# A change to a kernel

A Trainium2 kernel in Tile. Each change is traced through the code before it is run; then its result is given, and at the end why.

## The inputs

From the reference program:

~~~python
D_MODEL = 1024
BATCH = 1
SEQ = 512
DEPTH = 2
HALF = D_MODEL // 2
HGRN_HEADS = 4
HGRN_DIM = HALF // HGRN_HEADS
HGRN_CHUNK = 64
FOX_HEADS = 8
FOX_DIM = HALF // FOX_HEADS
LRU_WIDTH = HALF
LRU_BLOCKS = 8
LRU_BLOCK_DIM = LRU_WIDTH // LRU_BLOCKS
LRU_C = 8.0
CONV_WIDTH = 4
SB_HEADS = 8
SB_DIM = HALF // SB_HEADS
Q_BLOCK = 128
D_FF = -(-8 * D_MODEL // (3 * 256)) * 256
N_EVEN = (DEPTH + 1) // 2
N_ODD = DEPTH // 2
ALPHA = (2 * DEPTH) ** 0.25
BETA = (8 * DEPTH) ** -0.25
EVEN_IN = 7 * HALF + FOX_HEADS
ODD_IN = 2 * LRU_WIDTH + 3 * HALF
EPS = 1e-5
MLA_HEADS = 4
MLA_Q_LORA = 384
MLA_KV_LORA = 256
MLA_NOPE_DIM = 128
MLA_ROPE_DIM = 64
MLA_V_DIM = 128
MLA_WIDTH = MLA_HEADS * MLA_V_DIM
ROPE_THETA = 10000.0
MLSTM_HEADS = 4
MLSTM_HEAD_DIM = 64
MLSTM_WIDTH = MLSTM_HEADS * MLSTM_HEAD_DIM
MLSTM_CONV = 5
MLSTM_CHUNK = 64
FNET_GROUPS = 4
FNET_GROUP_DIM = 64
FNET_WIDTH = FNET_GROUPS * FNET_GROUP_DIM
MIX_WIDTH = MLA_WIDTH + MLSTM_WIDTH + FNET_WIDTH
def setup_inputs(seed=0):
    out = dict(first_inputs(seed))
    for name, value in second_inputs(seed + 1).items():
        if name != "x":
            out[name + "_2"] = value
    return out
def setup_inputs(seed=0):
    import zlib
    import numpy as np
    out = dict(_drawn_inputs(seed))
    spreads = {}
    factors = {'ev_fox_bf': 200.0,
     'hgrn_lb': 5.236,
     'ev_hgrn_norm_g': 8.0,
     'od_conv_b': 2.778,
     'od_gate_a_b': 8.0,
     'od_gate_x_b': 8.0,
     'ffn1_norm_2': 4.626,
     'mix_norm_2': 2.941,
     'mla_q_norm_2': 8.0,
     'mla_kv_norm_2': 8.0,
     'mlstm_conv_b_2': 3.094,
     'mlstm_i_bias_2': 8.0,
     'mlstm_head_norm_2': 22.623,
     'mlstm_skip_2': 8.0,
     'fnet_b_2': 14.085,
     'ffn2_norm_2': 6.132,
     'ple_gate_norm_2': 27.598,
     'ple_post_norm_2': 19.202,
     'final_norm_2': 21.867}
    for name, (base, spread) in spreads.items():
        noise = np.random.default_rng([zlib.crc32(name.encode()), seed]).standard_normal(out[name].shape)
        drawn = base * np.exp(spread * noise) if base else spread * noise
        out[name] = __import__('jax').numpy.asarray(drawn.astype(out[name].dtype))
    for name, factor in factors.items():
        out[name] = (out[name] * factor).astype(out[name].dtype)
    return out
~~~

## The kernel

This version passes the check below. Parts that the changes do not touch are left out, as marked.

~~~python
from contextlib import ExitStack
from itertools import chain, repeat
import numpy as np
import concourse.bass as bass
import concourse.tile as tile
from concourse import mybir
from concourse._compat import with_exitstack
F32 = mybir.dt.float32
F32R = mybir.dt.float32r
BF16 = mybir.dt.bfloat16
U8 = mybir.dt.uint8
I32 = mybir.dt.int32
# ... lines 13 to 15 left out
S = 512
D = 1024
# ... lines 18 to 22 left out
EPS2 = 1e-6
MAGIC = 12582912.0
LEVELS = (64, 32, 16, 8, 4, 2, 1)
HALF = (slice(0, 256), slice(256, 512))
# ... lines 27 to 127 left out
def pack_smalls(x):
    parts = {}
# ... lines 130 to 141 left out
        parts[n] = _cols(x[n + "_2"])
# ... lines 143 to 150 left out
    return where, np.ascontiguousarray(np.concatenate(list(parts.values()), axis=1))
def pack_blocks(x):
    parts = {"ga": _pair_blocks(x["od_gate_a_w"][0]), "gx": _pair_blocks(x["od_gate_x_w"][0])}
# ... lines 154 to 161 left out
    return where, np.ascontiguousarray(np.concatenate(list(parts.values()), axis=1))
def make_consts():
# ... lines 164 to 199 left out
    sc = 1.0 / np.sqrt(512.0 * 64.0)
# ... lines 201 to 205 left out
class K:
    def __init__(self, ctx, tc, aps, wwhere, swhere, bwhere, cwhere, debug=None):
        self.ctx, self.tc, self.nc = ctx, tc, tc.nc
        self.aps, self.ww, self.sw, self.bw, self.cw = aps, wwhere, swhere, bwhere, cwhere
# ... lines 210 to 214 left out
        self.wraw = P("wraw", 4)
        self.whl = P("whl", 3)
        self.tmp = P("tmp", 1)
        self.small = P("small", 1)
        self.mm = E(tc.tile_pool(name="mm", bufs=3, space=bass.MemoryType.PSUM))
        self.pss = E(tc.tile_pool(name="ps", bufs=2, space=bass.MemoryType.PSUM))
        self.pa = E(tc.tile_pool(name="pa", bufs=2, space=bass.MemoryType.PSUM))
        self.pc = E(tc.tile_pool(name="pc", bufs=1, space=bass.MemoryType.PSUM))
    def sc(self, name, i=0, n=1):
        o, _ = self.sw[name]
        return self.smalls[:, o + i:o + i + n]
    def cn(self, name):
        return self.cts[name]
    def load_consts(self, pool, names):
        o = self.cw[names[0]][0]
        n = sum(self.cw[k][1] for k in names)
        t = self.t("rsrow")[:, :n] if pool is None else pool.tile([128, n], F32, name="c_" + names[0])
        self.nc.gpsimd.dma_start(t, self.aps["consts"][:, o:o + n])
# ... lines 233 to 236 left out
    def as_bf16(self, pool, name):
        src = self.cn(name)
        t = pool.tile([128, src.shape[-1]], BF16, name="b_" + name)
        self.nc.vector.tensor_copy(t, src)
        return t
    def acc(self):
        return self.mm.tile([128, S], F32, tag="mm", name="mm")
    def ps(self, which):
        if which == "m":
            return self.acc()
        pool = {"s": self.pss, "a": self.pa, "c": self.pc}[which]
        return pool.tile([128, S], F32, tag="p" + which, name="p" + which)
    def t(self, tag):
        return self.tmp.tile([128, S], F32, tag=tag, name=tag, bufs=TMP[tag])
    def tap(self, name, ap):
        if self.debug is not None and name in self.debug:
            self.nc.sync.dma_start(self.debug[name], ap)
    def setup(self):
        nc, tc = self.nc, self.tc
        xT = self.aps["x"]
# ... lines 257 to 259 left out
        for cs in HALF:
            for i in range(8):
                nc.scalar.dma_start(self.h[i][:, cs], xT[i * 128:(i + 1) * 128, cs])
        n = self.aps["smalls"].shape[1]
        self.smalls = self.const.tile([128, n], F32, name="smalls")
        nc.scalar.dma_start(self.smalls, self.aps["smalls"])
        self.cts = {}
        self.load_consts(self.const, ["ident", "ca", "cb", "sel2", "selneg", "inv", "sgn"])
        for cs in HALF:
            for i in range(8):
                self.split(self.h[i][:, cs], self.xh[i][:, cs], self.xl[i][:, cs])
        self.ident = self.cn("ident")
        self.ones = self.const.tile([128, 128], F32, name="ones")
        nc.vector.memset(self.ones, 1.0)
        self.onesD = self.const.tile([128, 128], F32, name="onesD")
        nc.vector.memset(self.onesD, 1.0 / D)
# ... lines 276 to 279 left out
    def split(self, src, hi, lo, scale=None):
        nc = self.nc
        if scale is None:
            nc.scalar.copy(hi, src)
            nc.vector.tensor_tensor(lo, src, hi.bitcast(F32), op=ALU.subtract)
        else:
            nc.scalar.activation(hi, src, AF.Copy, scale=scale)
            nc.vector.scalar_tensor_tensor(lo, src, scale, hi.bitcast(F32), op0=ALU.mult, op1=ALU.subtract)
    def stack(self, st, lo, src, dup, scale=None):
        nc = self.nc
        lo = self.t("fh").bitcast(F32R) if lo is None else lo
        for e in range(2):
            r = slice(64 * e, 64 * e + 64)
            if scale is None:
                nc.scalar.copy(st[e][r], src[r])
            else:
                nc.scalar.activation(st[e][r], src[r], AF.Copy, scale=scale)
        for e in range(2):
            r = slice(64 * e, 64 * e + 64)
            if scale is None:
# ... lines 300 to 306 left out
    def wraw_load(self, name, i):
        off, n = self.ww[(name, i)]
        raw = self.wraw.tile([128, 1024], F32, tag="raw", name="raw")
        self.nc.sync.dma_start(raw[:, :n], self.aps["w"][off:off + 128 * n].rearrange("(p n) -> p n", p=128))
        return raw[:, :n]
    def wunit(self, name, i, tiles=None):
        raw = self.wraw_load(name, i)
        return self.wsplit(raw, tiles)
    def wsplit(self, raw, tiles=None):
        n = raw.shape[-1]
        if tiles is None:
            tiles = [self.whl.tile([128, 1024], F32R, tag=t, name=t) for t in ("whi", "wlo")]
        hi, lo = tiles[0][:, :n], tiles[1][:, :n]
        self.nc.scalar.copy(hi, raw)
        self.nc.vector.tensor_tensor(lo, raw, hi.bitcast(F32), op=ALU.subtract)
        return hi, lo
    def products(self, ps, w, xs):
        nc = self.nc
        n = len(xs)
        m = w[0].shape[-1] // n
        for k, (xh, xl) in enumerate(xs):
            wh, wl = (a[:, k * m:(k + 1) * m] for a in w)
            for i, (a, b) in enumerate(((wh, xh), (wh, xl), (wl, xh))):
                nc.tensor.matmul(ps[:m], a, b, start=(k == 0 and i == 0), stop=(k == n - 1 and i == 2))
    def gemm_halves(self, names):
        w = [self.wunit(*n) for n in names]
        ps = [self.acc() for _ in names]
        for cs in HALF:
            xs = [(a[:, cs], b[:, cs]) for a, b in self.xs]
            for a, o in zip(w, ps):
                self.products(o[:, cs], a, xs)
        return ps
    def gemm_steps(self, name, units, rhs, m=128, ps=None):
        nc = self.nc
        ps = self.acc() if ps is None else ps
        n = 3 * len(rhs)
        i = k = 0
        for idx, nk in units:
            hi, lo = self.wunit(name, idx)
# ... lines 346 to 354 left out
    def gemm_v_steps(self, name, nunits, per, width, lhs, first=0):
        nc = self.nc
        share = 512 // width
        banks = [self.acc() if i < 3 else self.ps("c") for i in range(4 // share)]
        ps = [banks[tb // share][:, tb % share * width:(tb % share + 1) * width] for tb in range(4)]
        nk = len(lhs)
        for u in range(nunits):
            hi, lo = self.wunit(name, first + u)
# ... lines 363 to 375 left out
    def finish(steps):
        while True:
            try:
                next(steps)
            except StopIteration as e:
                return e.value
    def gemm(self, *a, **k):
        return self.finish(self.gemm_steps(*a, **k))
    def gemm_v(self, *a, **k):
        return self.finish(self.gemm_v_steps(*a, **k))
    def stack_steps(self, w, name, i, tag, dup, scale=None):
        ps = yield from self.gemm_steps(name, ((i, 8),), self.xs)
# ... lines 388 to 392 left out
        nc.vector.scalar_tensor_tensor(v, v, -0.5, dst, op0=ALU.mult, op1=ALU.mult)
        nc.vector.tensor_tensor(v, v, dst, op=ALU.mult)
        nc.vector.scalar_tensor_tensor(dst, v, 1.5, dst, op0=ALU.add, op1=ALU.mult)
    def rows_from_sq(self, parts, denom, eps, out=None):
        nc = self.nc
        n = parts[0].shape[-1]
        ps = self.ps("c")[:, :n]
        ones = self.onesD if denom == D else self.ones
        for i, q in enumerate(parts):
            nc.tensor.matmul(ps, ones, q, start=(i == 0), stop=(i == len(parts) - 1))
        v = self.t("rsa")[:, :n]
        nc.vector.tensor_scalar(v, ps, 1.0 if denom == D else 1.0 / denom, eps, op0=ALU.mult, op1=ALU.add)
        r = self.t("rsrow")[:, :n] if out is None else out
        self.rsqrt(r, v)
        return r
    def sumsq(self, tiles):
        nc = self.nc
        acc = self.t("sqa")
        for i, x in enumerate(tiles):
            if i == 0:
                nc.scalar.activation(acc, x, AF.Square)
                continue
            sq = self.t("sq")
            nc.scalar.activation(sq, x, AF.Square)
            if i < len(tiles) - 1:
                nc.gpsimd.tensor_tensor(acc, acc, sq, op=ALU.add)
        return [acc, sq]
    def bound(self, ln=None, norm=None, kind="plain", defer=False):
        self.b_ln, self.b_norm, self.b_kind = ln, norm, kind
        self.b_rs, self.b_defer = None, defer
        self.b_s = self.t("ft") if ln is not None else None
        self.b_q = None
    def shift_take(self, m):
        nc = self.nc
        h = self.h
        if m == 1:
            self.b_t = self.t("ft")
        if 1 <= m <= 5:
            nc.gpsimd.tensor_tensor(self.b_t, h[0] if m == 1 else self.b_t, h[m], op=ALU.add)
        if m == 5:
# ... lines 433 to 437 left out
    def take(self, m, half, src, scale=1.0):
        cs = HALF[half]
        x = self.h[m][:, cs]
        self.nc.vector.scalar_tensor_tensor(x, src, scale, x, op0=ALU.mult, op1=ALU.add)
        if self.b_ln is not None:
            if 1 <= m < 7:
                s = self.b_s[:, cs]
                (self.nc.vector if half else self.nc.gpsimd).tensor_tensor(s, self.h[0][:, cs] if m == 1 else s, x, op=ALU.add)
            self.square(m, half)
        else:
            self.square(m, half)
            if not self.b_defer:
                self.operand(m, half)
        if m == 7:
            if self.b_ln is None and self.b_defer:
                for k in (0, 4, 1, 5, 2, 6, 3, 7):
                    self.operand(k, half)
            self.done(half)
    def square(self, m, half):
        nc = self.nc
        cs = HALF[half]
        if m == 0:
            if half == 0:
                self.b_q = self.t("sqa")
            nc.scalar.activation(self.b_q[:, cs], self.h[m][:, cs], AF.Square)
            return
        self.b_last = self.t("sq")[:, cs]
        nc.scalar.activation(self.b_last, self.h[m][:, cs], AF.Square)
        if m < 7:
            nc.gpsimd.tensor_tensor(self.b_q[:, cs], self.b_q[:, cs], self.b_last, op=ALU.add)
    def operand(self, m, half):
        if self.b_kind == "out" or self.b_kind == "seven" and half == 1 and m < 4:
            return
        cs = HALF[half]
        g = None if self.b_norm is None else self.sc(self.b_norm[0], self.b_norm[1] * 8 + m)
        self.split(self.h[m][:, cs], self.xh[m][:, cs], self.xl[m][:, cs], scale=g)
    def done(self, half):
        nc = self.nc
        cs = HALF[half]
        h = self.h
        if self.b_ln is not None:
            mu, sq = self.ps("c")[:, :256], self.ps("s")[:, :256]
            nc.tensor.matmul(mu, self.onesD, self.b_s[:, cs], start=True, stop=False)
            nc.tensor.matmul(sq, self.onesD, self.b_q[:, cs], start=True, stop=False)
            nc.tensor.matmul(mu, self.onesD, h[7][:, cs], start=False, stop=True)
            nc.tensor.matmul(sq, self.onesD, self.b_last, start=False, stop=True)
            mus = self.t("ft")[:, cs]
            nc.scalar.copy(mus, mu)
# ... lines 486 to 489 left out
            r = self.t("fh")[:, cs]
            self.rsqrt(r, v)
            for m in range(8):
# ... lines 493 to 496 left out
                g, b = self.sc("lng", self.b_ln * 8 + m), self.sc("lnb", self.b_ln * 8 + m)
                if self.b_norm is None and not (self.b_kind == "seven" and half == 1 and m < 4):
# ... lines 499 to 502 left out
                else:
                    nc.scalar.activation(x, y, AF.Identity, scale=g, bias=b)
                if self.b_norm is not None:
                    self.operand(m, half)
                    self.square(m, half)
        if self.b_norm is not None:
            if half == 0:
                self.b_rs = self.t("rsrow")
            self.rows_from_sq([self.b_q[:, cs], self.b_last], D, EPS2, out=self.b_rs[:, cs])
        if self.b_kind == "out":
            for m in range(8):
                y = self.t("ft")[:, cs]
                nc.vector.scalar_tensor_tensor(y, h[m][:, cs], self.sc(self.b_norm[0], m), self.b_rs[:, cs], op0=ALU.mult, op1=ALU.mult)
                (nc.sync if m % 2 else nc.scalar).dma_start(self.out[m * 128:(m + 1) * 128, cs], y)
    @property
    def xs(self):
        return list(zip(self.xh, self.xl))
    def out_halves(self, name, xs, nm, tiles, take):
        w = []
        for u in range(8 // nm):
            hi, lo = self.wunit(name, u, tiles(u))
            n = hi.shape[-1] // nm
            w += [(hi[:, k * n:(k + 1) * n], lo[:, k * n:(k + 1) * n]) for k in range(nm)]
        for half in range(2):
            for m in range(8):
                ps = self.acc()[:, :256]
                self.products(ps, w[m], [(a[:, HALF[half]], b[:, HALF[half]]) for a, b in xs])
                take(m, half, ps)
    def seven_operands(self, fp, rest):
        nc = self.nc
        L, R = HALF
        th, tl = [], []
        for j in range(4):
            if self.b_norm is None:
                xa, xb = self.h[j], self.h[j + 4]
            else:
                xa, xb = self.t("fa"), self.t("fa")
                for x, m in ((xa, j), (xb, j + 4)):
                    nc.vector.tensor_scalar(x, self.h[m], self.sc(self.b_norm[0], self.b_norm[1] * 8 + m), None, op0=ALU.mult)
            t1 = self.t("fh")[:, :256]
            tt = fp.tile([128, 3, 256], F32, name="tt", bufs=2)
            nc.vector.tensor_tensor(t1, xa[:, R], xa[:, L], op=ALU.subtract)
            nc.vector.tensor_tensor(tt[:, 0, :], xb[:, R], t1, op=ALU.subtract)
            nc.gpsimd.tensor_tensor(tt[:, 1, :], xb[:, R], xa[:, R], op=ALU.subtract)
            nc.gpsimd.tensor_tensor(tt[:, 2, :], xb[:, L], tt[:, 0, :], op=ALU.subtract)
            self.split(t1, self.xh[j][:, R], self.xl[j][:, R])
            a, b = (rest.tile([128, 3, 256], F32R, name=f"t{n}{j}") for n in "hl")
            self.split(tt, a, b)
            th.append(a)
            tl.append(b)
        part = lambda k0, cs: [(self.xh[k][:, cs], self.xl[k][:, cs]) for k in range(k0, k0 + 4)]
        late = lambda n: [(th[k][:, n, :], tl[k][:, n, :]) for k in range(4)]
        return {1: part(0, L), 2: part(4, L), 3: part(4, R), 5: part(0, R), 6: late(0), 7: late(1), 4: late(2)}
    def pair_steps(self, fp, name, q, x, tag):
# ... lines 557 to 560 left out
        s12, s34 = (fp.tile([128, 1024], F32, tag="sums", name="sums", bufs=2) for _ in range(2))
# ... lines 562 to 568 left out
        w4 = self.wsplit(a22, [fp.tile([128, 512], F32R, name=f"a22{n}", bufs=2) for n in "hl"])
        lo, hi = (lambda w: [a[:, :512] for a in w]), (lambda w: [a[:, 512:] for a in w])
        w = {1: lo(w1), 2: hi(w1), 5: lo(w2), 6: hi(w2), 7: lo(w3), 3: hi(w3), 4: w4}
        L, R = HALF
        o = fp.tile([128, 4, 256], F32, tag=tag, name=tag, bufs=2)
        a, b = self.ps("s"), self.ps("a")
        self.products(a[:, L], w[1], x[1])
        self.products(b[:, L], w[2], x[2])
        yield
        self.products(a[:, R], w[5], x[5])
        cc = self.t("fh").rearrange("p (n c) -> p n c", n=2)
        nc.scalar.copy(cc, a.rearrange("p (n c) -> p n c", n=2))
        self.products(b[:, R], w[6], x[6])
        nc.vector.tensor_tensor(o[:, 0:3:2, :], b.rearrange("p (n c) -> p n c", n=2), cc[:, 0:1, :].to_broadcast([128, 2, 256]), op=ALU.add)
        c = self.ps("s")
        self.products(c[:, L], w[3], x[3])
        self.products(c[:, R], w[7], x[7])
        nc.vector.tensor_tensor(o[:, 1:4:2, :], c.rearrange("p (n c) -> p n c", n=2), o[:, 2:3, :].to_broadcast([128, 2, 256]), op=ALU.add)
        d = self.ps("a")
        self.products(d[:, L], w[4], x[4])
        nc.vector.tensor_tensor(o[:, 2, :], o[:, 3, :], d[:, L], op=ALU.add)
        nc.gpsimd.tensor_tensor(o[:, 1:4:2, :], o[:, 1:4:2, :], cc[:, 1:2, :].to_broadcast([128, 2, 256]), op=ALU.add)
        return o.rearrange("p (m n) c -> p m (n c)", m=2)
    def ffn(self, names, scale, nxt):
        nc, tc = self.nc, self.tc
        g, u, d = names
# ... lines 595 to 601 stand in the diff
                for i in range(n):
                    wh, wl = self.wunit(d, 4 * c + i)
                    for j in range(8 // n):
                        m = i * (8 // n) + j
                        ps = self.acc()
                        cols = slice(j * n * 128, (j + 1) * n * 128)
                        self.products(ps, (wh[:, cols], wl[:, cols]), hidden(c))
                        if nxt.get("ln") is not None:
                            nc.vector.scalar_tensor_tensor(self.h[m], self.h[m], ALPHA if c == 0 else 1.0, ps, op0=ALU.mult, op1=ALU.add)
                        else:
                            nc.vector.scalar_tensor_tensor(self.h[m], ps, scale, self.h[m], op0=ALU.mult, op1=ALU.add)
                        if c == 3 and nxt.get("ln") is not None:
                            self.shift_take(m)
# ... lines 615 to 624 stand in the diff
                    next(su)
                a = self.finish(sg)
                b = self.finish(su)
                if rs is not None:
                    rb = rs.rearrange("p (o c) -> p o c", o=1).to_broadcast([128, 2, 512])
                    nc.gpsimd.tensor_tensor(a, a, rb, op=ALU.mult)
                nc.scalar.activation(a, a, AF.Silu)
                if rs is not None:
                    nc.gpsimd.tensor_tensor(a, a, rb, op=ALU.mult)
                nc.vector.tensor_tensor(b, a, b, op=ALU.mult)
                hh[q], hl[q] = (fp.tile([128, 2, S], F32R, name=f"h{n}", bufs=3) for n in "hl")
                self.split(b, hh[q], hl[q])
                if q == 10:
                    rest.close()
                elif q % 2 == 0 and q:
# ... lines 640 to 642 left out
            wp = rest.enter_context(tc.tile_pool(name="ffnw", bufs=1, side="right"))
            tiles = lambda u: [wp.tile([128, 1024], F32R, name=f"w{n}{u}") for n in "hl"]
            w4, w2 = [], []
            for i in range(4):
                wh, wl = self.wunit(d, 16 + i, tiles(i) if i == 3 else None)
                w4 += [(wh[:, j * 512:(j + 1) * 512], wl[:, j * 512:(j + 1) * 512]) for j in range(2)]
            for i in range(2):
                wh, wl = self.wunit(d, 20 + i, tiles(4 + i))
                w2 += [(wh[:, j * 256:(j + 1) * 256], wl[:, j * 256:(j + 1) * 256]) for j in range(4)]
            for half, cs in enumerate(HALF):
                for m in range(8):
                    ps = self.acc()[:, :256]
                    self.products(ps, w4[m], hidden(4, cs))
                    x = self.h[m][:, cs]
                    nc.vector.scalar_tensor_tensor(x, ps, scale, x, op0=ALU.mult, op1=ALU.add)
                for m in range(8):
                    ps = self.acc()[:, :256]
                    self.products(ps, w2[m], hidden(5, cs))
                    self.take(m, half, ps, scale)
            rest.close()
    def res_add(self, m, ps):
        self.nc.vector.tensor_tensor(self.h[m], self.h[m], ps, op=ALU.add)
    def lower_bounds(self, p, w):
        nc = self.nc
        lb3 = self.sc("lb", 0, 12).rearrange("p (r t) -> p r t", r=3)
# ... lines 668 to 684 left out
    def mixer_even(self, nxt):
        nc, tc = self.nc, self.tc
        with ExitStack() as st:
            p = st.enter_context(tc.tile_pool(name="even", bufs=1))
            w = st.enter_context(tc.tile_pool(name="evenw", bufs=2))
# ... lines 690 to 704 left out
            for hd in range(4):
                ps = fa[hd] if hd < 2 else self.gemm("fa", ((hd, 8),), self.xs)
# ... lines 707 to 714 left out
            for hd in range(4):
                ps = self.gemm("qa", ((hd, 8),), self.xs)
                q = p.tile([128, S], F32, name=f"qT{hd}")
                nc.scalar.copy(q, ps)
                qT.append(q)
            with tc.manual_schedule(engines={mybir.EngineType.PE}):
# ... lines 721 to 725 left out
                def values(name, v):
                    ps = yield from self.gemm_v_steps(name, 4, 2, 512, self.xs)
                    for tb in range(4):
                        nc.scalar.copy(v[:, tb, :], ps[tb])
                def decay():
                    psf = yield from self.gemm_steps("fb", ((0, 8),), self.xs, m=8)
# ... lines 732 to 739 left out
                def gate(hd):
                    ps = yield from self.gemm_steps("ga", ((hd, 8),), self.xs)
                    g = self.t("fa")
                    nc.scalar.activation(g, ps, AF.Silu)
                    o = qT[hd]
                    sq = self.t("sq")
                    nc.scalar.activation(sq, o, AF.Square)
                    r = self.rows_from_sq([sq], 128, EPS1)
                    nc.vector.scalar_tensor_tensor(o, o, self.sc("hng"), r, op0=ALU.mult, op1=ALU.mult)
                    nc.vector.tensor_tensor(o, o, g, op=ALU.mult)
                    self.tap(f"ya{hd}", o)
                def first_out():
                    for hd in range(4):
                        self.split(qT[hd], yh[hd], yl[hd])
                    self.bound(**nxt)
                    for m in range(8):
                        ps = yield from self.gemm_steps("ev_oa", ((m, 4),), self.xs[:4])
# ... lines 757 to 760 left out
                for n, _ in enumerate(chain(values("ia", va), decay(), pair(0), values("vb", vb))):
                    if n % 4 == 3:
                        next(hs, None)
# ... lines 764 to 766 left out
                fill = chain(pair(1), gate(0), pair(2), gate(1), pair(3), gate(2), gate(3), repeat(None, 9), first_out())
                self.finish(self.pipeline(self.fox_steps(w, prep, vb, c3, foxb, yb), 32, 2, hs, fill, 3))
                self.finish(fill)
            for pr in range(4):
                self.split(yb[pr], yh[4 + pr], yl[4 + pr])
        self.second_out("ev_ob", self.xs[4:])
    def second_out(self, name, xs):
        with self.tc.tile_pool(name="tail", bufs=1, side="right") as p:
            self.out_halves(name, xs, 2, lambda u: [p.tile([128, 1024], F32R, name=f"w{n}") for n in "hl"] if u == 3 else None, self.take)
# ... lines 776 to 892 left out
        live = {}
# ... lines 894 to 914 left out
    def transposed(self, pt, x, n):
# ... lines 916 to 919 left out
        nc.scalar.copy(pt[:, :n * 128], tp[:, :n * 128])
# ... lines 921 to 928 left out
    def block_diag(self, pool, name, nt):
# ... lines 930 to 933 left out
        src = self.aps["blocks"]
# ... lines 935 to 937 left out
    def mixer_odd(self, nxt):
        nc, tc = self.nc, self.tc
        with ExitStack() as st:
            p = st.enter_context(tc.tile_pool(name="odd", bufs=1))
            w = st.enter_context(tc.tile_pool(name="oddw", bufs=2))
# ... lines 943 to 947 left out
            lam = self.sc("lam", 0, 4)
# ... lines 949 to 971 left out
            with tc.manual_schedule(engines={mybir.EngineType.PE}):
# ... lines 973 to 977 left out
                def conv(t):
                    ps = xr[t] if t < 2 else (yield from self.gemm_steps("xr", ((t, 8),), self.xs))
                    x = self.t("ft")
                    nc.scalar.copy(x, ps)
                    c = xc[t]
                    nc.vector.tensor_scalar(c, x, self.sc("ocw", 3 * 4 + t), self.sc("ocb", t), op0=ALU.mult, op1=ALU.add)
                    for j in range(3):
                        d = 3 - j
                        nc.vector.scalar_tensor_tensor(c[:, d:], x[:, :S - d], self.sc("ocw", j * 4 + t), c[:, d:], op0=ALU.mult, op1=ALU.add)
                    yield
                def lru():
                    for t in range(4):
                        for bd, bias, o in ((bda, "gab", r_[t]), (bdx, "gxb", i_[t])):
                            ps = self.ps("s")
                            nc.tensor.matmul(ps, bd[:, t, :], xc[t], start=True, stop=True)
                            nc.scalar.activation(o, ps, AF.Sigmoid, bias=self.sc(bias, t))
# ... lines 994 to 998 left out
                    for t in range(4):
                        u = r_[t]
                        dn = self.t("fh")
# ... lines 1002 to 1009 left out
                def values():
                    ps = yield from self.gemm_v_steps("vd", 4, 2, 512, self.xs)
                    for tb in range(4):
                        nc.scalar.copy(vd[:, tb, :], ps[tb])
# ... lines 1014 to 1017 left out
                def gate(t):
                    ps = yield from self.gemm_steps("gr", ((t, 8),), self.xs)
                    nc.scalar.copy(r_[t], ps)
                def first_out():
# ... lines 1022 to 1025 left out
                    for t in range(4):
                        self.split(a_[t], yh[t], yl[t])
                    yield from repeat(None, 12)
                    self.bound(**nxt)
                    for m in range(8):
                        ps = yield from self.gemm_steps("od_oa", ((m, 4),), self.xs[:4])
# ... lines 1032 to 1036 left out
                side = lru()
                for n, _ in enumerate(chain(pair(0), values())):
                    if n % 4 == 3:
                        next(side, None)
                for _ in side:
                    pass
                yd = [p.tile([128, S], F32, tag=f"xc{t}", name=f"yd{t}") for t in range(4)]
                fill = chain(pair(1), gate(0), pair(2), gate(1), gate(2), pair(3), gate(3), first_out())
                self.finish(self.pipeline(self.stick_steps(w, prep, vd, sbb, yd), 32, 2, side, fill, 3))
                self.finish(fill)
            for pr in range(4):
                self.split(yd[pr], yh[4 + pr], yl[4 + pr])
        self.second_out("od_ob", self.xs[4:])
    def stick_steps(self, w, prep, vd, sbb, yd):
        nc = self.nc
        live = {}
        def first(j, fill):
            pr, e, b = j // 8, j // 4 % 2, j % 4
            while pr not in prep:
                next(fill)
# ... lines 1057 to 1072 left out
        def third(j):
            pr, e, b = j // 8, j // 4 % 2, j % 4
            self.weighted(yd[pr], vd, 2 * pr + e, e, b, live.pop(j))
            if j % 8 == 7:
                self.tap(f"yd{pr}", yd[pr])
        return first, second, third
    def rope_tables(self, pool):
        nc, tc = self.nc, self.tc
        a, f, t, q = (pool.tile([128, 128], F32, name=f"rope{k}") for k in range(4))
        pi_ = pool.tile([128, 128], I32, name="rope_p")
        for g in range(4):
            nc.gpsimd.dma_start(pi_[32 * g:32 * g + 32, :], self.aps["pos"][:, g * 128:(g + 1) * 128].to_broadcast([32, 128]))
# ... lines 1085 to 1090 stand in the diff
            nc.gpsimd.tensor_tensor(x, x, t, op=ALU.subtract)
        def add_scaled(x, y, c):
            nc.gpsimd.tensor_scalar(t, y, c, None, op0=ALU.mult)
            nc.gpsimd.tensor_tensor(x, x, t, op=ALU.add)
        for e in (24, 16, 8, 0):
            turn = _turns(e)
            chi = float(np.round(turn * 65536.0) / 65536.0)
            clo = float(np.float32(turn - chi))
            nc.gpsimd.tensor_scalar(q, a, float(2.0 ** -e), MAGIC, op0=ALU.mult, op1=ALU.add)
            nc.gpsimd.tensor_scalar(q, q, -MAGIC, None, op0=ALU.add)
            add_scaled(a, q, -float(2 ** e))
            add_scaled(f, q, clo)
            nc.gpsimd.tensor_scalar(q, q, chi, None, op0=ALU.mult)
# ... lines 1104 to 1119 stand in the diff
        nc.gpsimd.tensor_scalar(self.sinT, self.sinT, self.cn("sgn"), None, op0=ALU.mult)
    def rope(self, dst, x, swapped, tag="fa"):
        nc = self.nc
        t = self.t(tag)
        nc.vector.tensor_tensor(t, swapped, self.sinT, op=ALU.mult)
        nc.vector.tensor_tensor(dst, x, self.cosT, op=ALU.mult)
        nc.vector.tensor_tensor(dst, dst, t, op=ALU.add)
    def conv5(self, x, i, t, c):
        nc = self.nc
        col = lambda j: self.sc("mlstm_conv_w", (i * 5 + j) * 2 + t)
# ... lines 1130 to 1134 left out
    def mixer2(self, i, nxt):
        nc, tc = self.nc, self.tc
        with ExitStack() as st:
            p = st.enter_context(tc.tile_pool(name="m2", bufs=1))
# ... lines 1139 to 1144 left out
            rs = self.b_rs
            st.enter_context(tc.manual_schedule(engines={mybir.EngineType.PE}))
            def proj(name, k, tag, p=p, ps=None):
                if ps is None:
                    ps = yield from self.gemm_steps(name, ((k, 8),), self.xs)
                t = p.tile([128, S], F32, tag=tag, name=tag)
                nc.vector.tensor_tensor(t, ps, rs, op=ALU.mult)
# ... lines 1152 to 1155 left out
            sp = st.enter_context(ExitStack())
            mp = sp.enter_context(tc.tile_pool(name="mlstm", bufs=1))
            with tc.tile_pool(name="gates", bufs=1, side="right") as gp:
# ... lines 1159 to 1162 left out
                next(gates)
                for t in range(2):
                    self.conv5(mx[t], i, t, xc[t])
                    nc.scalar.activation(xc[t], xc[t], AF.Silu, bias=self.sc("mlstm_conv_b", i * 2 + t))
# ... lines 1167 to 1169 left out
                for tb in range(4):
                    nc.tensor.transpose(tp[:, tb * 128:(tb + 1) * 128], rs[:, tb * 128:(tb + 1) * 128], self.ident)
                rst = p.tile([128, 4], F32, name="rst")
                nc.scalar.copy(rst, tp.rearrange("p (t c) -> p t c", t=4)[:, :, 0])
# ... lines 1174 to 1178 left out
                ps = self.gemm_v(f"mv{i}", 2, 4, 256, self.xs)
# ... lines 1180 to 1182 left out
                fin.append(proj_now(f"fin{i}", 1, "fin1"))
                mo = [proj_now(f"mo{i}", 0, "mo0", mp)]
                (gcol, em), rows = self.finish(gates)
                mo.append(proj_now(f"mo{i}", 1, "mo1", mp))
            for k, x in enumerate(cq):
                self.split(x, xh[k], xl[k])
            lp = st.enter_context(tc.tile_pool(name="mla", bufs=1, side="right"))
# ... lines 1190 to 1192 left out
            for k, x in enumerate(ckv):
                self.split(x, xh[3 + k], xl[3 + k])
# ... lines 1195 to 1206 left out
            for j in range(5):
                next(first)
                if j < 2:
                    next(heads)
# ... lines 1211 to 1213 left out
            fp = st.enter_context(tc.tile_pool(name="mlaw", bufs=1))
            def first_out():
                for t in range(2):
                    self.split(xc[t], xh[1 + t], xl[1 + t])
                yield from self.fnet(fp, i, fin)
# ... lines 1219 to 1223 left out
            late.append(chain(self.mla_maps(fp, i, 2, mla), self.mla_maps(fp, i, 3, mla), first_out()))
# ... lines 1225 to 1229 left out
    def relay(queue):
        while True:
            if queue:
                next(queue[0], None)
            yield
    def latent_norm(self, tiles, name, i, dim):
        nc = self.nc
        n = len(tiles)
        r = self.rows_from_sq(self.sumsq(tiles), dim, EPS2)
        for k, x in enumerate(tiles):
            nc.vector.scalar_tensor_tensor(x, x, self.sc(name, i * n + k), r, op0=ALU.mult, op1=ALU.mult)
    def mlstm_gates(self, pool, p, i, krx):
# ... lines 1242 to 1246 left out
        self.log_sigmoid_rows(lf, krx[32:48, :], self.sc(f"fbias{i}")[:16], 16)
        gm = p.tile([128, S], F32, name="g_m")
        nc.gpsimd.memset(gm, 0.0)
        for d in range(2):
            rv = (lambda a: a) if d == 0 else (lambda a: a[:, ::-1])
            one = self.t("fh")[:16]
# ... lines 1253 to 1257 left out
            g = self.t("fh")[:16]
            nc.vector.scalar_tensor_tensor(g, krx[0:16, :], self.sc(f"ib{i}")[:16], fl, op0=ALU.add, op1=ALU.subtract)
# ... lines 1260 to 1262 left out
            for b in (0, 1, 2, 3) if d == 0 else (3, 2, 1, 0):
                sl = slice(b * 128, (b + 1) * 128)
                nc.vector.tensor_tensor_scan(rv(G[:, sl]), rv(g[:, sl]), rv(g[:, sl]), 0.0 if carry is None else carry, op0=ALU.max, op1=ALU.max)
# ... lines 1266 to 1273 left out
            for s in range(4):
                run = None
                for tb in range(s, 4) if d == 0 else range(s, -1, -1):
                    sl = slice(tb * 128, (tb + 1) * 128)
                    if run is None:
# ... lines 1279 to 1286 left out
            hi, t = self.t("fh").bitcast(F32R), self.t("fh")
            nc.scalar.copy(hi, R)
# ... lines 1289 to 1315 left out
    def mlstm_steps(self, w, i, qk, mv, xc, mfb, gcol, em, rows, mo):
        nc = self.nc
        live, outs, late = {}, {}, {}
        hm = {}
        def first(j, fill):
# ... lines 1321 to 1328 left out
            for d in range(2):
# ... lines 1330 to 1338 left out
                a.append(x)
# ... lines 1340 to 1343 left out
        def third(j):
            h, s = j // 4, j % 4
            if s == 0:
                outs[h] = self.ps("c"), self.acc()
# ... lines 1348 to 1357 left out
            for d in range(2):
# ... lines 1359 to 1366 left out
                else:
                    t = self.t("fh").rearrange("p (t c) -> p t c", t=4)[:, :, 0:64]
                    nc.vector.tensor_tensor(t, o4[:, :, 0:64], db, op=ALU.mult)
                    nc.vector.tensor_tensor(y, y, t, op=ALU.add)
            if h % 2:
                t = h // 2
                hn = self.mlstm_norm(w, hm[t])
                late.setdefault(j + 4, []).append(lambda: self.mlstm_finish(i, t, hn, xc[t], mo[t]))
        def rest():
# ... lines 1376 to 1378 left out
        first.rest = rest
        return first, second, third
    def mlstm_norm(self, w, hm):
# ... lines 1382 to 1386 left out
        nc.vector.tensor_scalar(v, v, 1.0 / 64.0, EPS2, op0=ALU.mult, op1=ALU.add)
# ... lines 1388 to 1390 left out
    def mlstm_finish(self, i, t, hn, xc, mo):
# ... lines 1392 to 1396 left out
        nc.scalar.activation(x, tp, AF.Copy, scale=self.sc("mlstm_head_norm", i * 2 + t))
        nc.vector.scalar_tensor_tensor(xc, xc, self.sc("mlstm_skip", i * 2 + t), x, op0=ALU.mult, op1=ALU.add)
        nc.vector.tensor_tensor(xc, xc, mo, op=ALU.mult)
        self.tap(f"ym{i}{t}", xc)
    def mla_key(self, lp, krx, mla):
        nc = self.nc
        kd = self.acc()
        nc.tensor.matmul(kd, self.cn("dup")[64:128, :], krx[64:128, :], start=True, stop=True)
        ks = self.acc()
        nc.tensor.matmul(ks, self.cn("permd")[64:128, :], krx[64:128, :], start=True, stop=True)
        kr = self.t("ft")
        self.rope(kr, kd, ks)
        mla["kh"], mla["kl"] = (lp.tile([128, S], F32R, name=f"kr{n}") for n in "hl")
        self.split(kr, mla["kh"], mla["kl"])
    def mla_queries(self, i, mla):
        nc = self.nc
        mla["t"] = []
        for k in range(2):
            ps = self.gemm(f"uqr{i}", ((k, 3),), self.xs[:3])
            t = self.t("ft")
            nc.scalar.copy(t, ps)
            mla["t"].append(t)
    def mla_rest(self, p, lp, i, mla):
        nc = self.nc
        mla["qr"] = []
        for k in range(2):
            ps = self.acc()
            nc.tensor.matmul(ps, self.cn("perm"), mla["t"][k], start=True, stop=True)
            t = self.t("fa")
            self.rope(t, mla["t"][k], ps, "fh")
# ... lines 1427 to 1430 left out
        for k in range(2):
            ps = yield from self.gemm_v_steps(f"ukv{i}", 1, 2, 256, self.xs[3:5], k)
            for tb in range(4):
                nc.scalar.copy(v[:, tb, 256 * k:256 * k + 256], ps[tb])
    def mla_maps(self, lp, i, h, mla):
        for name, k, xs in (("q", 3, self.xs[:3]), ("k", 2, self.xs[3:5])):
            ps = yield from self.gemm_steps(f"u{name}n{i}", ((h, k),), xs)
            hi, lo = (lp.tile([128, S], F32R, name=f"{name}n{n}", bufs=2) for n in "hl")
            nc = self.nc
            nc.scalar.copy(hi, ps)
# ... lines 1441 to 1443 left out
    def mla_steps(self, mla):
        nc = self.nc
        scale = 192.0 ** -0.5
        live = {}
        def first(j, fill):
            h, b = j // 4, j % 4
            while ("k", h) not in mla:
                next(fill)
# ... lines 1452 to 1464 left out
        def third(j):
# ... lines 1466 to 1472 left out
            nc.scalar.copy(self.xh[k][:, sl], o[:, 0:128])
            nc.vector.tensor_tensor(self.xl[k][:, sl], o[:, 0:128], self.xh[k][:, sl].bitcast(F32), op=ALU.subtract)
        return first, second, third
    def fnet(self, p, i, fin):
        nc = self.nc
        bdw = self.block_diag(p, f"fw{i}", 2)
        cs = [self.cn("c64"), self.cn("s64")]
        dft = p.tile([128, 1281], F32, name="dft")
        nc.sync.dma_start(dft, self.aps["dft"])
        tab, alt = dft[:, :1024].rearrange("p (b s) -> p b s", b=2), dft[:, 1024:]
        for t in range(2):
            z = fin[t]
            ab, mid = self.acc(), self.ps("c")
            nc.tensor.matmul(mid[:, :128], cs[0], z[:, 256:384], start=True, stop=True)
            for a in range(2):
                f = self.t("fh")[:, :256]
                nc.vector.tensor_tensor(f[:, 1:256], z[:, 1:256], z[:, 257:512][:, ::-1], op=(ALU.add, ALU.subtract)[a])
                if a == 0:
                    nc.scalar.copy(f[:, 0:1], z[:, 0:1])
# ... lines 1492 to 1497 left out
            nc.scalar.copy(abs_, ab.rearrange("p (k c) -> p k c", c=128))
# ... lines 1499 to 1501 left out
            eo = self.acc()
# ... lines 1503 to 1507 left out
            y = self.t("ft")
            nc.scalar.copy(y[:, 0:257:256], e[:, 0:257:256])
# ... lines 1510 to 1513 left out
            ps = self.acc()
            nc.tensor.matmul(ps, bdw[:, t, :], y, start=True, stop=True)
            z = self.t("fa")
            nc.vector.tensor_scalar(z, ps, self.sc("fnet_b", i * 2 + t), None, op0=ALU.add)
            self.tap(f"yf{i}{t}", z)
            self.split(z, self.xh[3 + t], self.xl[3 + t])
# ... lines 1520 to 1555 stand in the diff
                self.nc.sync.dma_start(self.debug[name][i * 128:(i + 1) * 128, :], self.h[i])
    def run(self, out):
        self.out = out
        self.setup()
        self.mixer_even(dict(ln=0, kind="seven"))
        self.taph("ln0a")
        self.ffn(("a_g0", "a_u0", "a_d0"), 1.0, dict(ln=1))
        self.taph("ln0b")
        self.mixer_odd(dict(ln=2, kind="seven"))
        self.taph("ln1a")
        tab = self.ctx.enter_context(self.tc.tile_pool(name="rope", bufs=1))
        self.cosT = tab.tile([128, S], F32, name="cosT")
        self.sinT = tab.tile([128, S], F32, name="sinT")
        self.ffn(("a_g1", "a_u1", "a_d1"), 1.0, dict(ln=3, norm=("ffn1_norm", 0), kind="seven"))
        self.taph("ln1b")
        for i in range(2):
            self.ffn((f"b1_g{i}", f"b1_u{i}", f"b1_d{i}"), 0.5, dict(norm=("mix_norm", i)))
            self.taph(f"f1_{i}")
            self.mixer2(i, dict(norm=("ffn2_norm", i), kind="seven"))
# ... lines 1575 to 1577 left out
            self.ple(i, dict(norm=("ffn1_norm", 1), kind="seven") if i == 0 else dict(norm=("fin_norm", 0), kind="out"))
# ... lines 1579 to 1607 left out
def kernel_body(ctx, tc, aps, wheres, out, debug=None):
    k = K(ctx, tc, aps, *wheres, debug=debug)
    k.run(out)
def kernel(**inputs):
# ... lines 1612 to 1615 left out
    feeds, aps = {}, {}
    for n, a in arrays.items():
        feeds[f"in_{n}"] = a
        aps[n] = nc.dram_tensor(f"in_{n}", a.shape, mybir.dt.from_np(a.dtype), kind="ExternalInput").ap()
    out = nc.dram_tensor("out_0", (D, S), F32, kind="ExternalOutput").ap()
    with tile.TileContext(nc, schedule_with_timeline_sim=True) as tc:
        kernel_body(tc, aps, wheres, out)
    r = _run(nc, [feeds], core_ids=[0])
    return np.ascontiguousarray(r.results[0]["out_0"].T)[None]
~~~

## The check

Each version is built for the chip and then run in the instruction-level simulator with its race detector on. The run must end, and the outputs must be finite and agree with the reference within bounds. A version can fail by a data race, a semaphore race, a deadlock, NaN or inf, wrong values, a read of memory that it has not written, or a refusal by the build. The simulator fills memory that was never written with NaN and refuses most reads of bytes that still belong to an earlier tile. Tile gives a tile its slot at its first write; tiles of one tag take their slots in the order in which the code first writes them, while other ready work may be reordered; a deadlock over slots is found when the kernel is built.

## Change 1, to the kernel above

~~~diff
--- before.py
+++ after.py
@@ -595,7 +595,8 @@
         rs = self.b_rs
         with tc.tile_pool(name="ffn", bufs=1) as fp:
             rest = ExitStack()
-            x = self.seven_operands(fp, rest.enter_context(tc.tile_pool(name="ffnx", bufs=1, side="right")))
+            xp = rest.enter_context(tc.tile_pool(name="ffnx", bufs=1, side="right"))
+            x = self.seven_operands(fp, xp)
             hh, hl = {}, {}
             def down(c):
                 n = len(CHUNKS[c]) * 2
@@ -615,10 +616,9 @@
             def hidden(c, cs=slice(None)):
                 return [(hh[q][:, k, cs], hl[q][:, k, cs]) for q in CHUNKS[c] for k in range(2)]
             for q in range(NF // 2):
-                if g == "a_g1" and q == 1:
-                    self.rope_tables(fp)
-                if g == "a_g1" and q == 8:
-                    self.rope_sines()
+                if g == "a_g1":
+                    rope = self.rope_tables(xp) if q == 0 else rope
+                    next(rope, None)
                 sg, su = self.pair_steps(fp, g, q, x, "og"), self.pair_steps(fp, u, q, x, "ou")
                 if q == 0:
                     next(sg)
@@ -1085,6 +1085,7 @@
         nc.gpsimd.tensor_copy(a, pi_)
         nc.gpsimd.tensor_scalar(a, a, self.cn("inv"), None, op0=ALU.mult)
         nc.gpsimd.memset(f, 0.0)
+        yield
         def wrap(x):
             nc.gpsimd.tensor_scalar(t, x, MAGIC, None, op0=ALU.add)
             nc.gpsimd.tensor_scalar(t, t, -MAGIC, None, op0=ALU.add)
@@ -1104,16 +1105,17 @@
             wrap(q)
             nc.gpsimd.tensor_tensor(f, f, q, op=ALU.add)
             wrap(f)
+            yield
         add_scaled(f, a, float(1.0 / (2.0 * np.pi)))
         wrap(f)
         nc.gpsimd.tensor_scalar(a, f, 0.25, None, op0=ALU.add)
         wrap(a)
+        yield
         for src, dst in ((f, self.sinT), (a, self.cosT)):
             for r in range(4):
                 for g in range(4):
                     nc.gpsimd.tensor_copy(dst[32 * r:32 * r + 32, g * 128:(g + 1) * 128], src[32 * g:32 * g + 32, :])
-    def rope_sines(self):
-        nc = self.nc
+            yield
         two_pi = 6.283185
         for dst in (self.sinT, self.cosT):
             nc.scalar.activation(dst, dst, AF.Sin, scale=two_pi)
@@ -1520,36 +1522,47 @@
             yield
     def ple(self, i, nxt):
         nc, tc = self.nc, self.tc
-        with tc.tile_pool(name="ple", bufs=1) as p:
-            ph, pl = [], []
-            for k in range(2):
-                x = p.tile([128, S], F32, name=f"p{k}")
-                nc.sync.dma_start(x, self.aps["p"][i, k * 128:(k + 1) * 128, :])
-                a = p.tile([128, S], F32R, name=f"ph{k}")
-                b = p.tile([128, S], F32R, name=f"pl{k}")
-                self.split(x, a, b)
-                ph.append(a)
-                pl.append(b)
-            e = []
+        rs = self.b_rs
+        with tc.tile_pool(name="ple", bufs=1, side="right") as p:
+            w = []
             for m in range(8):
-                ps = self.gemm(f"plep{i}", ((m, 2),), list(zip(ph, pl)))
-                t = p.tile([128, S], F32, name=f"e{m}")
-                nc.scalar.copy(t, ps)
-                e.append(t)
-            re = self.rows_from_sq(self.sumsq(e), D, EPS2)
-            for m in range(8):
-                nc.vector.scalar_tensor_tensor(e[m], e[m], self.sc("ple_post_norm", i * 8 + m), re, op0=ALU.mult, op1=ALU.mult)
-            rs = self.b_rs
+                tiles = [p.tile([128, 1024], F32R, name=f"w{n}{m}") for n in "hl"] if m > 2 else None
+                w.append(self.wunit(f"pleg{i}", m, tiles))
+            e = [p.tile([128, S], F32, name=f"e{m}") for m in range(8)]
             self.bound(**nxt, defer=True)
-            def take(m, half, ps):
+            def gate(m, half, t):
                 cs = HALF[half]
-                t = self.t("ft")[:, cs]
+                ps = self.acc()[:, :256]
+                self.products(ps, w[m], [(a[:, cs], b[:, cs]) for a, b in self.xs])
                 nc.vector.tensor_tensor(t, ps, rs[:, cs], op=ALU.mult)
                 nc.scalar.activation(t, t, AF.Sigmoid)
-                nc.gpsimd.tensor_tensor(t, t, e[m][:, cs], op=ALU.mult)
+            def take(m, half, t):
+                nc.gpsimd.tensor_tensor(t, t, e[m][:, HALF[half]], op=ALU.mult)
                 self.take(m, half, t)
-            tiles = lambda u: [p.tile([128, 1024], F32R, name=f"w{n}{u}") for n in "hl"] if u > 2 else None
-            self.out_halves(f"pleg{i}", self.xs, 1, tiles, take)
+            with tc.tile_pool(name="ple1", bufs=1, side="right") as q:
+                g = [q.tile([128, 256], F32, name=f"g{m}") for m in range(8)]
+                for m in range(8):
+                    gate(m, 0, g[m])
+                ph, pl = [], []
+                for k in range(2):
+                    x = q.tile([128, S], F32, name=f"p{k}")
+                    nc.sync.dma_start(x, self.aps["p"][i, k * 128:(k + 1) * 128, :])
+                    a = q.tile([128, S], F32R, name=f"ph{k}")
+                    b = q.tile([128, S], F32R, name=f"pl{k}")
+                    self.split(x, a, b)
+                    ph.append(a)
+                    pl.append(b)
+                for m in range(8):
+                    ps = self.gemm(f"plep{i}", ((m, 2),), list(zip(ph, pl)))
+                    nc.scalar.copy(e[m], ps)
+                re = self.rows_from_sq(self.sumsq(e), D, EPS2)
+                for m in range(8):
+                    nc.vector.scalar_tensor_tensor(e[m], e[m], self.sc("ple_post_norm", i * 8 + m), re, op0=ALU.mult, op1=ALU.mult)
+                    take(m, 0, g[m])
+            for m in range(8):
+                t = self.t("ft")[:, HALF[1]]
+                gate(m, 1, t)
+                take(m, 1, t)
     def taph(self, name):
         if self.debug is not None and name in self.debug:
             for i in range(8):
~~~

### Trace

1. The diff by hunk.
   - `ffn`: the `ffnx` pool gets the name `xp`; `seven_operands(fp, xp)` is unchanged in substance.
   - `ffn` loop: `rope_tables(xp)` becomes a generator made at `q == 0` and stepped once per q. Its five [128,128] tiles move from `fp` to `xp`.
   - `rope_tables`: yields are added, and the `rope_sines` body becomes its tail. It touches `sinT`, `cosT`.
   - `ple`: pool `ple` goes to the right side. All eight `pleg` weights load first, then come the half-0 gates into `g0..g7`, the `plep` products into `e0..e7`, the half-0 takes, and the half-1 gates and takes. It touches tags `whi`, `wlo`, `mm`, `ft`, `rsrow`, `sqa`, `sq`.

2. The generator's steps. D_FF = 11·256 = 2816, so NF = 22 if it counts blocks of 128, and q runs 0..10, matching `if q == 10: rest.close()`.
   - q=0 runs the position load and `memset(f)`.
   - q=1..4 run e = 24, 16, 8, 0.
   - q=5 runs `add_scaled(f, a, ...)` and the wraps.
   - q=6 copies `sinT`, and q=7 copies `cosT`.
   - q=8 runs both `AF.Sin` activations and the `sgn` scaling, and `next(rope, None)` absorbs the end.

   Does any scratch outlive `xp`? The last reads of `f` and `a` are the copies at q=6 and q=7, before the close at q=10. The sine tail touches only `sinT`, `cosT` and the constant `sgn`; `sinT` and `cosT` live in the pool `rope`, opened in `run` before this call. Closed.

3. Is `rope` bound when read? `rope = self.rope_tables(xp) if q == 0 else rope` reads the name only from q=1 on. `wrap` and `add_scaled` are defined after the first yield and used later in the same generator frame. The operations are GpSimd on SBUF and ScalarE on SBUF, with no PSUM operand. Closed.

4. Space for the rope tiles: 5 × 512 B = 2560 B leave `fp` and enter `xp` while both pools are open. The joint peak does not grow.

   Space for `ple`: weights 5·2·4 KiB = 40, `e` 8·2 = 16, `g` 8·1 = 8, and `p`/`ph`/`pl` 12, so 76 KiB. It was 68 before. The `ffn` phase with the same long-lived pools holds in `fp`:
   - `h` tiles 24 KiB
   - `sums` 8
   - `a22` 8
   - `og`/`ou` 16
   - `tt` 6

   That is 62 KiB, plus 24 KiB of `t{n}{j}` in `xp`: 86 KiB. The new `ple` stays under a phase that already fits. Closed.

5. `rs` and `rsrow` in `ple`. `rs = self.b_rs` is taken before `self.bound(**nxt, defer=True)` clears it. The order of `rsrow` tiles is `rs`, then `re`, then the next `b_rs` in `done(0)`, with `rs` read again by the half-1 gates. The removed code has the same sequence: `re` from `rows_from_sq`, then the takes with `rs[:, cs]`. The demand on that tag therefore does not rise. `bound` with `ln` None takes no `ft`, and `b_q` is made only in `square(0, 0)`, after `sumsq(e)` is consumed. Closed.

6. Operand values. Does a half-0 take spoil what a half-1 gate reads? `operand(k, 0)` writes columns `HALF[0]` of `xh`, `xl`; `gate(m, 1, t)` reads columns `HALF[1]`. Half 0's gates all stand before the first `take`. Each `g[m]` is written by `tensor_tensor(t, ps, rs[:, cs])` before `Sigmoid` and the GpSimd multiply read it. Closed.

7. The weight slots. `wunit(f"pleg{i}", m, tiles)` has `tiles = None` for m = 0, 1, 2, so `wsplit` takes `self.whl.tile(..., tag=t)` for `whi` and `wlo`. The pool is `P("whl", 3)`, which reads as three slots per tag.
   - `pleg` 0: slot 0 of each tag
   - `pleg` 1: slot 1
   - `pleg` 2: slot 2

   m = 3..7 have their own tiles in `p`. These three are read twice: in `gate(m, 0, g[m])`, and again in `gate(m, 1, t)` at the end of `ple`.

8. Between those two reads stands `self.gemm(f"plep{i}", ((m, 2),), ...)`. Its `gemm_steps` runs `hi, lo = self.wunit(name, idx)` with no tiles, so it also draws from `whl`. The first `plep` unit is the fourth tile of `whi`. Which slot can it get? Slot 0 is freed only when every reader of `pleg` 0 is done, and the last reader is the matmul of `gate(0, 1, t)`. Slots 1 and 2 wait in the same way for `gate(1, 1)` and `gate(2, 1)`.

9. Can the scheduler issue `gate(0, 1)` before `plep` 0, since `ple` is not in a `manual_schedule` block? Its weights and half-1 operands are ready. Its output is `self.acc()[:, :256]`, a tile of tag `mm`. The tag's tiles in code order are eight for the half-0 gates, eight for `plep` 0..7 (`ps = self.acc()` in `gemm_steps`), then the one for `gate(0, 1)`. Tiles of one tag are first written in code order, so tile 17 cannot be written before tile 9.

10. Tile 9 is first written by the `plep` 0 matmul, which needs `whi` tile 4 from `nc.scalar.copy(hi, raw)`. The ring is:
    - `copy(hi)` for `plep` 0 waits for a `whi` slot
    - that slot waits for the matmul of `gate(0, 1)`, or of `gate(1, 1)` or `gate(2, 1)`
    - those matmuls wait for their `mm` tiles
    - those tiles wait behind `plep` 0's `mm` tile
    - that tile waits for `copy(hi)`

    Was this present before? The old `ple` ran every `plep` product before `out_halves` took the `pleg` weights, so each `plep` weight was released after its own matmuls and no later `whl` tile stood between the two halves. Lines 346 to 354 are left out, but the `wunit` call and the `acc` call are printed before them.

11. Forecast: the rope half should behave, and the riskier `ple` reorder should not. Three `whl` slots are held across eight further requests for the same tags, and the `mm` order blocks the only escape. This ring holds on every schedule and should be found when the kernel is built, before any value is computed. One hidden point is the body of `P`, whose second argument is read as the slot count.

Verdict before the run: it deadlocks (chance of passing: 4 in 100).

### Result

The version deadlocked.

~~~text
DeadlockException: Deadlock detected!
Tile whi_24024 (needed by I-24026, InstTensorCopy from kernel.py::320) is waiting for a slot of tag 'whi' (without tag= or offset=, a tile's tag is its name) of pool 'whl' (bufs=3); all of that tag's slots are held by whi_23728, whi_23734, whi_23740.
Tile raw_24078 (needed by I-24079, InstDMACopy from kernel.py::310) is waiting for a slot of tag 'raw' (without tag= or offset=, a tile's tag is its name) of pool 'wraw' (bufs=4); all of that tag's slots are held by raw_24022, raw_24036, raw_24050, raw_24064.
If the tiles on a line above must be live at the same time, raise bufs= for their tag or give some of them another tag.
  line 1634, in kernel: with tile.TileContext(nc, schedule_with_timeline_sim=True) as tc:
~~~

## Trying a fix

Step 10's ring: the holders whi_23728, whi_23734 and whi_23740 are `pleg` 0 to 2, and whi_24024 is the first `plep` unit's tile. The four held `raw` slots only queue behind it. Moving `pleg` 2 into `p` leaves one `whl` slot circulating.

~~~diff
--- before.py
+++ after.py
@@ -1527,5 +1527,5 @@
             w = []
             for m in range(8):
-                tiles = [p.tile([128, 1024], F32R, name=f"w{n}{m}") for n in "hl"] if m > 2 else None
+                tiles = [p.tile([128, 1024], F32R, name=f"w{n}{m}") for n in "hl"] if m > 1 else None
                 w.append(self.wunit(f"pleg{i}", m, tiles))
             e = [p.tile([128, S], F32, name=f"e{m}") for m in range(8)]
~~~

Each `plep` unit can take the third `whi` and `wlo` slot and frees it after its own matmuls, which wait for no half-1 gate, so the ring is open. The new pair adds 8 KiB: `ple` and `ple1` reach 84 KiB, under the 86 KiB that step 4 counts for `ffn`. The remaining risk is a fault in the moved code that the build never reached, or a placement limit; both look small. Chance of passing: 87 in 100.

The patched version passed the check.

The run confirms that returning one slot of each tag opens the ring, and that 84 KiB in `ple` and `ple1` can be placed; it does not check step 4's 86 KiB for `ffn`. It was not run on a chip. The patch cures the fault and keeps the new order. It costs 8 KiB, and with one slot left a `plep` unit's split waits for the previous unit's matmuls. The matmuls of `gemm_steps` stand in lines left out; that a `plep` weight has no later reader than its own unit's matmuls is read from the printed calls, and the passing build agrees with it.

## Why change 1 failed

The rule, from the message and the stated first-write order: a tag's slots must not all be held by tiles whose last reader comes after a later request for that tag and cannot run before that request is met. The original kernel was protected because `ple` finished all `plep` products before `out_halves` took the `pleg` weights, so no later request to `whl` stood between two reads of a held weight.

On a chip. The build stops while the instructions are being ordered, so no program exists and nothing reaches a chip.

The trace in hindsight. Steps 7 to 10 decided it, and their counts hold: 3 slots, 8 half-0 gates and 8 `plep` products put `gate(0, 1)` at `mm` tile 17.

Step 7 rested on reading `P("whl", 3)` as three slots, its body being left out; the message's `bufs=3` settles that. The message confirms three `whi` holders and a waiter, without saying which weights they are. The order of the code makes the holders `pleg` 0 to 2, and the patch bears this out: it takes only `pleg` 2 out of `whl`, and the deadlock is gone. It does not print the `mm` edge of the ring. The NF = 22 of step 2 remains an assumption. The trace did not mention the `raw` queue, which only follows from the first block.

Step 11 expected the rope half to behave. The patched version passed with that half unchanged.

To carry over. When a reordering keeps tiles of a shared tag live for longer, count the tag's slots against every request made between a tile's first write and its last reader. Then check whether anything, such as another tag's first-write order, keeps that last reader from running before the request is met.
